# A change to a kernel

A Trainium2 kernel in Tile. Each change is traced through the code before it is run; then its result is given, and at the end why.

## The inputs

From the reference program:

~~~python
D_MODEL = 1024
BATCH = 1
SEQ = 512
DEPTH = 1
DEC_BATCH = 8
DEC_SEQ = 1
PAST_LEN = 4096
PAGE_SIZE = 128
D_POOL = D_MODEL // 2
POOL_WINDOWS = (2, 4, 8, 16)
POOL_GROUPS = len(POOL_WINDOWS)
POOL_GW = D_POOL // POOL_GROUPS
POOL_STATE = max(POOL_WINDOWS) - 1
D_RNN = D_MODEL
RNN_HEADS = 8
RNN_HD = D_RNN // RNN_HEADS
CONV_WIDTH = 4
LRU_C = 8.0
D_CHUNK = D_MODEL // 2
CHUNK = 128
CHUNK_GROUPS = 4
CHUNK_GW = D_CHUNK // CHUNK_GROUPS
N_BRANCH = 3
D_FF = 3 * D_MODEL
FFN_CONV = 3
EPS = 1e-6
IN_COLS = D_POOL + 2 * D_RNN + 2 * D_CHUNK + N_BRANCH * D_MODEL
IN_SPLITS = (D_POOL, D_POOL + D_RNN, D_POOL + 2 * D_RNN, D_POOL + 2 * D_RNN + 2 * D_CHUNK)
kernel_name = 'hybrid_pool_rglru_chunkmlp_decode_step'
_first_inputs = setup_inputs
_narrow_inputs = setup_inputs
~~~

The reference program's inputs, by name, type and shape:

~~~text
x_prompt: float32 [1, 512, 1024]
x_sample: float32 [8, 1, 1024]
state_pool: float32 [1, 8, 15, 512]
state_rnn_conv: float32 [1, 8, 3, 1024]
state_rnn_h: float32 [1, 8, 1024]
state_ffn_conv: float32 [1, 8, 2, 3072]
norm1_g: float32 [1, 1024]
w_in: float32 [1, 1024, 6656]
pool_w: float32 [1, 4, 128, 128]
pool_scale: float32 [1, 512]
rnn_conv_w: float32 [1, 4, 1024]
rnn_conv_b: float32 [1, 1024]
lru_wa: float32 [1, 8, 128, 128]
lru_ba: float32 [1, 1024]
lru_wx: float32 [1, 8, 128, 128]
lru_bx: float32 [1, 1024]
lru_lambda: float32 [1, 1024]
chunk_vnorm_g: float32 [1, 512]
chunk_ws: float32 [1, 4, 128, 128]
chunk_bs: float32 [1, 4, 128]
w_pa: float32 [1, 512, 1024]
w_pb: float32 [1, 1024, 1024]
w_pc: float32 [1, 512, 1024]
w_o: float32 [1, 1024, 1024]
norm2_g: float32 [1, 1024]
ffn_wg: float32 [1, 1024, 3072]
ffn_wu: float32 [1, 1024, 3072]
ffn_conv_w: float32 [1, 3, 3072]
ffn_conv_b: float32 [1, 3072]
ffn_wd: float32 [1, 3072, 1024]
final_norm_g: float32 [1024]
~~~

## The kernel

This version passes the check below. Lines that stand in the diff are not repeated here, as marked.

~~~python
# ... lines 1 to 4 stand in the diff
import concourse.tile as tile
from concourse import mybir
from concourse._compat import with_exitstack
F32 = mybir.dt.float32
F32R = mybir.dt.float32r
AF = mybir.ActivationFunctionType
ALU = mybir.AluOpType
PSUM = bass.MemoryType.PSUM
P = 128
D = 1024
SEQ = 512
NS = 8
T = SEQ + NS
TH = T // 2
KD = D // P
DP = 512
DC = 512
FF = 3 * D
# ... lines 23 to 29 stand in the diff
_PARAMS = [
    ("g1", 8), ("rcw", 32), ("rcb", 8), ("ba", 8), ("bx", 8), ("lam", 8), ("psc", 4), ("gv", 4),
    ("g2", 8), ("fcw", 72), ("fcb", 24), ("gf", 8), ("ws0", 4), ("bs0", 4),
]
PCOL, _o = {}, 0
for _n, _c in _PARAMS:
    PCOL[_n] = (_o, _c)
    _o += _c
NPAR = _o
S_H, S_RC, S_FF, S_PL = 0, 64, 64 + 192, 64 + 192 + 384
NSTATE = S_PL + 480
@with_exitstack
def trunk_kernel(ctx: ExitStack, tc: tile.TileContext, t: dict, o: dict):
    nc = tc.nc
    v, s, g, te = nc.vector, nc.scalar, nc.gpsimd, nc.tensor
    const = ctx.enter_context(tc.tile_pool(name="const", bufs=1))
    wp = ctx.enter_context(tc.tile_pool(name="wp", bufs=2))
    ap_ = ctx.enter_context(tc.tile_pool(name="act", bufs=1))
    pp = ctx.enter_context(tc.tile_pool(name="pp", bufs=4, space=PSUM))
    ctx.enter_context(tc.manual_schedule())
    def A(name, dt=F32, w=T):
        return ap_.tile([P, 536], dt, name=name, tag="a", bufs=NA)[:, :w]
    def PS(name):
        return pp.tile([P, 2, 512], F32, name=name, tag="ps")
    def acc(ps):
        return ps[:, :, :TH]
    def two(x):
# ... lines 57 to 227 stand in the diff
        v.scalar_tensor_tensor(l, x, sc_, f(h), op0=ALU.mult, op1=ALU.subtract)
        return h, l
    def square_add(a, x, name):
        q = A(name)
        s.activation(q, x, AF.Square)
        if a is None:
# ... lines 234 to 281 stand in the diff
        def conv():
            y = A(f"bc{j}")
            d["bc"] = y
            s.activation(y[:, :SEQ], ext[:, 0:SEQ], AF.Identity, scale=pc("rcw", j), bias=pc("rcb", j))
            for r in range(1, 4):
                v.scalar_tensor_tensor(y[:, :SEQ], ext[:, r:r + SEQ], pc("rcw", 8 * r + j), y[:, :SEQ],
# ... lines 288 to 318 stand in the diff
            h = A(f"h{j}")
            hs[j] = h
            v.tensor_tensor_scan(h[:, :SEQ], a[:, :SEQ], b[:, :SEQ], 0.0, op0=ALU.mult, op1=ALU.add)
# ... lines 322 to 426 stand in the diff
    def vtrans(c):
        ps = PS("vt")
        for k in range(4):
            te.transpose(ps[:, 0, k * P:(k + 1) * P], vt[k][:, c * P:(c + 1) * P], ident)
        vtok[c] = A(f"vtok{c}", w=512)
        s.activation(vtok[c], ps[:, 0, :], AF.Copy)
    def vmix(k):
        ps = PS("vm")
        for c in range(4):
            te.matmul(ps[:, 0, c * P:(c + 1) * P], vtok[c][:, k * P:(k + 1) * P], wsT[:, k, :], start=True, stop=True)
        m = A(f"mix{k}")
# ... lines 438 to 554 stand in the diff
}
def _layout(w):
    w = {k: np.asarray(a) for k, a in w.items()}
    con = np.ascontiguousarray
    def feat(a):
        return np.moveaxis(a.reshape(*a.shape[:-1], -1, P), -1, 0)
    def cols(a, nk, cw):
        n = a.shape[1] // cw
# ... lines 563 to 579 stand in the diff
    spread = lambda a: np.broadcast_to(a[None], (P, 4))
    r["par"] = con(np.concatenate([
        feat(w["norm1_g"][0]), feat(w["rnn_conv_w"][0]).reshape(P, 32), feat(w["rnn_conv_b"][0]),
        feat(w["lru_ba"][0]), feat(w["lru_bx"][0]), feat(w["lru_lambda"][0]), feat(w["pool_scale"][0]),
        feat(w["chunk_vnorm_g"][0]), feat(w["norm2_g"][0]), feat(w["ffn_conv_w"][0]).reshape(P, 72),
        feat(w["ffn_conv_b"][0]), feat(w["final_norm_g"]), spread(w["chunk_ws"][0][:, 0, 0]),
        spread(w["chunk_bs"][0][:, 0]),
    ], 1))
    sp, sr, sh, sf = (w[n][0] for n in ("state_pool", "state_rnn_conv", "state_rnn_h", "state_ffn_conv"))
    r["sts"] = con(np.concatenate([
        feat(sh).transpose(0, 2, 1).reshape(P, 64), feat(sr).transpose(0, 3, 2, 1).reshape(P, 192),
        feat(sf).transpose(0, 3, 2, 1).reshape(P, 384), feat(sp).transpose(0, 3, 1, 2).reshape(P, 480),
    ], 1))
    r["state_pool"], r["state_rnn_conv"], r["state_ffn_conv"] = con(sp), con(sr), con(sf)
    return r
def _results(r):
    y = r["y"].transpose(2, 1, 0).reshape(T, D)
    out, so = {}, 0
    for n, a, b in (("pool", 4, 23), ("rc", 8, 11), ("h", 8, 9), ("ff", 24, 10), ("cv", 4, 8)):
        q = r["small"][:, so:so + a * b].reshape(P, a, b)
        out[n] = q.transpose(2, 1, 0).reshape(b, a * P)
        so += a * b
    def state(n, rows, old):
        q = out[n]
        new = np.concatenate([r[old], q[rows:, None, :]], 1) if old else q[rows:]
        return q[None, None, :rows], new[None]
    pool = state("pool", 15, "pool_old")
    rconv = state("rc", 3, "rconv_old")
    ffn = state("ff", 2, "ffn_old")
    con = np.ascontiguousarray
    return tuple(con(a) for a in (
        y[None, :SEQ], y[SEQ:, None], *pool, *rconv, out["h"][None, :1], out["h"][None, 1:], *ffn,
        out["cv"][None, :, None, :],
    ))
def kernel(**inputs):
    import concourse.bacc as _bacc
    import concourse.tile as _tile
    from concourse.bass_utils import run_bass_kernel_spmd as _run
    nc = _bacc.Bacc("TRN2", target_bir_lowering=False, num_devices=1)
    arrays = {f"in_{n}": a for n, a in _layout(inputs).items()}
    t = {n[3:]: nc.dram_tensor(n, a.shape, F32, kind="ExternalInput").ap() for n, a in arrays.items()}
    o = {n: nc.dram_tensor(f"out_{n}", shape, F32, kind="ExternalOutput").ap() for n, shape in _OUTS.items()}
    with _tile.TileContext(nc) as tc:
        trunk_kernel(tc, t, o)
    r = _run(nc, [arrays], core_ids=[0])
    return _results({n: r.results[0][f"out_{n}"] for n in _OUTS})
~~~

## The check

Each version is built for the chip and then run in the instruction-level simulator with its race detector on. The run must end, and the outputs must be finite and agree with the reference within bounds. A version can fail by a data race, a semaphore race, a deadlock, NaN or inf, wrong values, a read of memory that it has not written, or a refusal by the build. The simulator fills memory that was never written with NaN and refuses most reads of bytes that still belong to an earlier tile. Tile gives a tile its slot at its first write; tiles of one tag take their slots in the order in which the code first writes them, while other ready work may be reordered; a deadlock over slots is found when the kernel is built.

## Change 1, to the kernel above

~~~diff
--- before.py
+++ after.py
@@ -1,4 +1,3 @@
-from collections import deque
 from contextlib import ExitStack
 import numpy as np
 import concourse.bass as bass
@@ -23,7 +22,6 @@
 MF = FF // P
 HALF = MF // 2
 KW = 6
-CW = 256
 EPS = 1e-6
 WINDOWS = (2, 4, 8, 16)
 T_A, T_BX, T_BG, T_U, T_V, T_GA, T_GB, T_GC = 0, 4, 12, 20, 24, 28, 36, 44
@@ -57,171 +55,162 @@
         return x.rearrange("p (h c) -> p h c", h=2)
     def f(x):
         return x.bitcast(F32)
-    xT = []
-    for k in range(KD):
-        x = A(f"x{k}")
-        nc.sync.dma_start(x, t["x"][:, k, :])
-        xT.append(x)
+    xT = [A(f"x{k}") for k in range(KD)]
     par = const.tile([P, NPAR], F32, name="par")
     nc.scalar.dma_start(par, t["par"])
     sts = const.tile([P, NSTATE], F32, name="sts")
-    nc.gpsimd.dma_start(sts, t["sts"])
     wsT = const.tile([P, 4, P], F32, name="wsT")
-    nc.gpsimd.dma_start(wsT, t["wsT"])
     bsb = const.tile([P, 4, P], F32, name="bsb")
-    nc.gpsimd.dma_start(bsb.rearrange("p g i -> p (g i)"), t["bs"].partition_broadcast(P))
     def pc(n, i=0, m=1):
         c = PCOL[n][0] + i
         return par[:, c:c + m]
-    chunks = []
     class Chunk:
-        def __init__(self, src, nk, cols):
-            self.src, self.nk, self.cols, self.n = src, nk, cols, nk * cols
-            chunks.append(self)
-        def load(self):
-            self.raw = wp.tile([P, 2048], F32, name="raw", bufs=3)
-            nc.sync.dma_start(self.raw[:, :self.n], self.src)
-        def split(self, parts=1):
-            self.h = wp.tile([P, 2048], F32R, name="wh", bufs=3)
-            self.l = wp.tile([P, 2048], F32R, name="wl", bufs=3)
-            st = self.n // parts
-            for i in range(parts):
-                q = slice(i * st, (i + 1) * st)
-                s.activation(self.h[:, q], self.raw[:, q], AF.Copy)
-                v.tensor_sub(self.l[:, q], self.raw[:, q], f(self.h[:, q]))
-        def w(self, k, c):
-            a = k * self.cols + c * P
-            return self.h[:, a:a + P], self.l[:, a:a + P]
-    def mm(ps, w, x, first, last):
+        def __init__(self, src, nk, nt=1, tag="", size=1024):
+            self.src, self.nk, self.nt, self.tag, self.size = src, nk, nt, tag, size
+            self.n = nk * nt * P
+        def load(self, parts=(0, None)):
+            if not hasattr(self, "raw"):
+                self.raw = wp.tile([P, self.size], F32, name="raw" + self.tag, bufs=2 if self.tag else RAW)
+            q = slice(parts[0] * P, parts[1] * P if parts[1] else self.n)
+            nc.sync.dma_start(self.raw[:, q], self.src[:, q])
+        def high(self, parts=(0, None)):
+            if not hasattr(self, "h"):
+                self.h = wp.tile([P, self.size], F32R, name="wh" + self.tag, bufs=2 if self.tag else HS)
+            q = slice(parts[0] * P, parts[1] * P if parts[1] else self.n)
+            s.activation(self.h[:, q], self.raw[:, q], AF.Copy)
+        def low(self, parts=(0, None)):
+            if not hasattr(self, "l"):
+                self.l = wp.tile([P, self.size], F32R, name="wl" + self.tag, bufs=2 if self.tag else LS)
+            q = slice(parts[0] * P, parts[1] * P if parts[1] else self.n)
+            v.tensor_sub(self.l[:, q], self.raw[:, q], f(self.h[:, q]))
+        def w(self, k, a=0):
+            c = (k * self.nt + a) * P
+            return self.h[:, c:c + P], self.l[:, c:c + P]
+    def mm(ps, w, x, first, last, halves=(0, 1)):
         ops = ((w[0], x[0]), (w[0], x[1]), (w[1], x[0]))
         for n, (ww, xx) in enumerate(ops):
-            for h in range(2):
+            for h in halves:
                 te.matmul(ps[:, h, :TH], ww, xx[:, h * TH:(h + 1) * TH],
                           start=first and n == 0, stop=last and n == 2)
-    bg = deque()
-    def run_bg(n):
-        for _ in range(n):
-            if bg:
-                bg.popleft()()
-    nxt = [0, 0]
-    def prefetch(i):
-        while nxt[0] <= min(i + 3, len(chunks) - 1):
-            chunks[nxt[0]].load()
-            nxt[0] += 1
-        while nxt[1] <= min(i + 1, len(chunks) - 1):
-            chunks[nxt[1]].split(4 if nxt[1] == 0 else 1)
-            nxt[1] += 1
-    def proj(c, X, post, nbg=3, late=0):
-        i = chunks.index(c)
-        prefetch(i)
-        nt, nk = c.cols // P, c.nk
-        if late:
-            pss = [PS("pj") for _ in range(nt)]
-            for a in range(nt):
-                for k in range(nk - late):
-                    mm(pss[a], c.w(k, a), X[k], k == 0, False)
-            for a in range(nt):
-                for k in range(nk - late, nk):
-                    mm(pss[a], c.w(k, a), X[k], False, k == nk - 1)
-                post(a, pss[a])
-                run_bg(nbg)
-        else:
-            for a in range(nt):
-                ps = PS("pj")
-                for k in range(nk):
-                    mm(ps, c.w(k, a), X[k], k == 0, k == nk - 1)
-                post(a, ps)
-                run_bg(nbg)
-    c_lru = Chunk(t["lru"], 16, P)
-    c_bx = [Chunk(t["w_in"][(T_BX + 2 * i) // 2], KD, CW) for i in range(4)]
-    chunks.remove(c_lru)
-    chunks.insert(2, c_lru)
-    c_a = [Chunk(t["w_in"][(T_A + 2 * i) // 2], KD, CW) for i in range(2)]
-    c_pw = Chunk(t["pool_w"], 4, P)
-    c_ga, c_pa, c_v, c_u, c_gc, c_pc = [], [], [], [], [], []
-    for i in range(4):
-        c_ga.append(Chunk(t["w_in"][(T_GA + 2 * i) // 2], KD, CW))
-        c_pa.append(Chunk(t["w_pa"][i], 4, CW))
-    for i in range(2):
-        c_v.append(Chunk(t["w_in"][(T_V + 2 * i) // 2], KD, CW))
-    for i in range(2):
-        c_u.append(Chunk(t["w_in"][(T_U + 2 * i) // 2], KD, CW))
-    for i in range(4):
-        c_gc.append(Chunk(t["w_in"][(T_GC + 2 * i) // 2], KD, CW))
-        c_pc.append(Chunk(t["w_pc"][i], 4, CW))
-    c_bg = [Chunk(t["w_in"][(T_BG + 2 * i) // 2], KD, CW) for i in range(4)]
-    c_gb = [Chunk(t["w_in"][(T_GB + 2 * i) // 2], KD, CW) for i in range(4)]
-    c_pb = [Chunk(t["w_pb"][i], KD, CW) for i in range(4)]
-    c_wo = [Chunk(t["w_o"][i], KD, CW) for i in range(4)]
-    c_ff = []
-    for p in range(2):
-        gu, dn = [], []
-        for i in range(HALF // 2):
-            gu.append((Chunk(t["wg"][p * HALF // 2 + i], KD, CW), Chunk(t["wu"][p * HALF // 2 + i], KD, CW)))
-        for i in range(4):
-            dn.append([Chunk(t["wd"][p, i, q], KW, CW) for q in range(2)])
-        c_ff.append((gu, dn))
-    chunks[0].load()
-    chunks[1].load()
-    nxt[0] = 2
+    now = [0.0]
+    later = []
+    def after(n, fn):
+        later.append((now[0] + n, len(later) + done[0], fn))
+    done = [0]
+    def run_later(until):
+        while later and min(later)[0] <= until:
+            e = min(later)
+            later.remove(e)
+            done[0] += 1
+            e[2]()
+    def chain(n, fns):
+        for i, fn in enumerate(fns):
+            if fn:
+                after(n + i, fn)
+    jobs, order = [], []
+    def job(parts, post, pre=None, halves=(0, 1)):
+        jobs.append((parts, post, pre, halves))
+        for c, _, _ in parts:
+            if c not in order:
+                order.append(c)
+    def run_jobs():
+        ahead = [(LOADS, "raw", Chunk.load), (HLEAD, "h", Chunk.high), (LLEAD, "l", Chunk.low)]
+        at = [0] * 3
+        for parts, post, pre, halves in jobs:
+            if pre:
+                pre()
+            i = max(order.index(c) for c, _, _ in parts)
+            for n, (lead, what, fn) in enumerate(ahead):
+                while at[n] <= min(i + lead, len(order) - 1):
+                    if not hasattr(order[at[n]], what):
+                        fn(order[at[n]])
+                    at[n] += 1
+            ps = PS("pj")
+            n, tot = 0, sum(c.nk for c, _, _ in parts)
+            for c, a, X in parts:
+                for k in range(c.nk):
+                    mm(ps, c.w(k, a), X(k), n == 0, n == tot - 1, halves)
+                    n += 1
+            now[0] += tot / 8 * len(halves) / 2
+            post(ps)
+            run_later(now[0] + 1e-6)
+        run_later(1e9)
+    def win(i):
+        return Chunk(t["w_in"][i], KD)
+    c_lru = [Chunk(t["lru"][i], 4, 1, "q", 512) for i in range(4)]
+    c_pw = Chunk(t["pool_w"], 4, 1, "q", 512)
     ones = const.tile([P, 1], F32, name="ones")
     g.memset(ones, 1.0)
     ident = const.tile([P, P], F32, name="ident")
     g.memset(ident, 1.0)
     g.affine_select(out=ident, in_=ident, compare_op=ALU.is_equal, fill=0.0, base=0,
                     pattern=[[-1, P]], channel_multiplier=1)
-    g.affine_select(out=wsT, in_=wsT, compare_op=ALU.is_ge, fill=0.0, base=0,
-                    pattern=[[0, 4], [1, P]], channel_multiplier=-1)
-    rc = const.tile([P, 16], F32, name="rc")
-    g.iota(rc, pattern=[[1, 16]], base=1, channel_multiplier=0, allow_small_or_imprecise_dtypes=True)
-    v.reciprocal(rc, rc)
+    onesr = const.tile([P, P], F32R, name="onesr")
+    v.tensor_copy(onesr, ones.to_broadcast([P, P]))
     small = const.tile([P, 4 * 23 + 8 * 11 + 8 * 9 + 24 * 10 + 4 * 8], F32, name="small")
     so, views = 0, {}
     for n, a, b in (("pool", 4, 23), ("rc", 8, 11), ("h", 8, 9), ("ff", 24, 10), ("cv", 4, 8)):
         views[n] = small[:, so:so + a * b].rearrange("p (a b) -> p a b", b=b)
         so += a * b
+    rc = const.tile([P, 16], F32, name="rc")
     hb = const.tile([P, 16], F32, name="hb")
-    v.tensor_scalar_mul(hb, par[:, PCOL["ba"][0]:PCOL["ba"][0] + 16], 0.5)
     sp2 = const.tile([P, 8], F32, name="sp2")
-    lam = pc("lam", 0, 8)
     sc = [const.tile([P, 8], F32, name=f"sc{i}") for i in range(4)]
-    v.tensor_scalar_mul(sc[0], lam, -1.0)
-    v.tensor_tensor(sc[1], sc[0], lam, op=ALU.max)
-    s.activation(sc[2], sc[1], AF.Exp, scale=-1.0)
-    v.tensor_scalar_add(sc[1], sc[2], 2.0)
-    v.reciprocal(sc[3], sc[1])
-    v.tensor_mul(sc[1], sc[2], sc[3])
-    v.tensor_mul(sc[2], sc[1], sc[1])
-    v.tensor_scalar(sc[3], sc[2], 1.0 / 17, 1.0 / 15, op0=ALU.mult, op1=ALU.add)
-    for n in (13, 11, 9, 7, 5, 3, 1):
-        v.tensor_mul(sc[3], sc[3], sc[2])
-        v.tensor_scalar_add(sc[3], sc[3], 1.0 / n)
-    v.tensor_mul(sc[3], sc[3], sc[1])
-    v.tensor_scalar(sc[0], sc[0], 0.0, 2.0, op0=ALU.max, op1=ALU.mult)
-    v.scalar_tensor_tensor(sp2, sc[3], 4.0, sc[0], op0=ALU.mult, op1=ALU.add)
+    rst = const.tile([P, 8, NS], F32, name="rst")
+    fst = const.tile([P, MF, NS], F32, name="fst")
+    cx = const.tile([P, MF, NS], F32, name="cx")
     rcs = sts[:, S_RC:S_FF].rearrange("p (j r b) -> p j r b", j=8, r=3)
     ffs = sts[:, S_FF:S_PL].rearrange("p (m r b) -> p m r b", m=MF, r=2)
     pls = sts[:, S_PL:].rearrange("p (g b r) -> p g b r", g=4, b=NS)
     h0s = sts[:, S_H:S_RC].rearrange("p (j b) -> p j b", b=NS)
-    def state_conv(name, n, taps, st, w, b):
-        r = const.tile([P, n, NS], F32, name=name)
-        x = const.tile([P, n, NS], F32, name=name + "x")
+    def state_conv(r, n, taps, st, w, b):
         bc = lambda q: q.unsqueeze(2).to_broadcast([P, n, NS])
         for i in range(taps):
-            d = r if i == 0 else x
+            d = r if i == 0 else cx[:, :n]
             g.tensor_tensor(d, st[:, :, i, :], bc(pc(w, i * n, n)), op=ALU.mult)
-            g.tensor_tensor(r, r, x if i else bc(pc(b, 0, n)), op=ALU.add)
-        return r
-    rst = state_conv("rst", 8, 3, rcs, "rcw", "rcb")
-    fst = state_conv("fst", MF, 2, ffs, "fcw", "fcb")
-    nc.gpsimd.dma_start(o["pool_old"], t["state_pool"][:, 1:, :])
-    nc.gpsimd.dma_start(o["rconv_old"], t["state_rnn_conv"][:, 1:, :])
-    nc.gpsimd.dma_start(o["ffn_old"], t["state_ffn_conv"][:, 1:, :])
+            g.tensor_tensor(r, r, d if i else bc(pc(b, 0, n)), op=ALU.add)
+    def constants():
+        nc.gpsimd.dma_start(sts, t["sts"])
+        nc.gpsimd.dma_start(wsT, t["wsT"])
+        nc.gpsimd.dma_start(bsb.rearrange("p g i -> p (g i)"), t["bs"].partition_broadcast(P))
+        g.iota(rc, pattern=[[1, 16]], base=1, channel_multiplier=0, allow_small_or_imprecise_dtypes=True)
+        g.affine_select(out=wsT, in_=wsT, compare_op=ALU.is_ge, fill=0.0, base=0,
+                        pattern=[[0, 4], [1, P]], channel_multiplier=-1)
+        state_conv(rst, 8, 3, rcs, "rcw", "rcb")
+        state_conv(fst, MF, 2, ffs, "fcw", "fcb")
+        nc.gpsimd.dma_start(o["pool_old"], t["state_pool"][:, 1:, :])
+        nc.gpsimd.dma_start(o["rconv_old"], t["state_rnn_conv"][:, 1:, :])
+        nc.gpsimd.dma_start(o["ffn_old"], t["state_ffn_conv"][:, 1:, :])
+    def softplus():
+        lam = pc("lam", 0, 8)
+        v.reciprocal(rc, rc)
+        v.tensor_scalar_mul(hb, par[:, PCOL["ba"][0]:PCOL["ba"][0] + 16], 0.5)
+        v.tensor_scalar_mul(sc[0], lam, -1.0)
+        v.tensor_tensor(sc[1], sc[0], lam, op=ALU.max)
+        s.activation(sc[2], sc[1], AF.Exp, scale=-1.0)
+        v.tensor_scalar_add(sc[1], sc[2], 2.0)
+        v.reciprocal(sc[3], sc[1])
+        v.tensor_mul(sc[1], sc[2], sc[3])
+        v.tensor_mul(sc[2], sc[1], sc[1])
+        v.tensor_scalar(sc[3], sc[2], 1.0 / 17, 1.0 / 15, op0=ALU.mult, op1=ALU.add)
+        for n in (13, 11, 9, 7, 5, 3, 1):
+            v.tensor_mul(sc[3], sc[3], sc[2])
+            v.tensor_scalar_add(sc[3], sc[3], 1.0 / n)
+        v.tensor_mul(sc[3], sc[3], sc[1])
+        v.tensor_scalar(sc[0], sc[0], 0.0, 2.0, op0=ALU.max, op1=ALU.mult)
+        v.scalar_tensor_tensor(sp2, sc[3], 4.0, sc[0], op0=ALU.mult, op1=ALU.add)
     def hilo(x, name):
         h, l = A(name + "h", F32R), A(name + "l", F32R)
         s.activation(h, x, AF.Copy)
         v.tensor_sub(l, x, f(h))
         return h, l
+    def hilos(xs, names):
+        r = [(A(n + "h", F32R), A(n + "l", F32R)) for n in names]
+        for x, (h, _) in zip(xs, r):
+            s.activation(h, x, AF.Copy)
+        for x, (h, l) in zip(xs, r):
+            v.tensor_sub(l, x, f(h))
+        return r
     def hilo_scaled(x, sc_, name):
         h, l = A(name + "h", F32R), A(name + "l", F32R)
         s.activation(h, x, AF.Copy, scale=sc_)
@@ -234,48 +223,53 @@
             return q
         v.tensor_add(a, a, q)
         return a
-    def rstd_small(sums, d, name):
-        ps = PS(name + "p")
-        for q in range(5):
-            c0 = q * P if q < 4 else T - P
-            for n, sm in enumerate(sums):
-                te.matmul(ps[:, 0, q:q + 1], sm[:, c0:c0 + P], ones, start=n == 0, stop=n == len(sums) - 1)
-        w = [const.tile([P, 8], F32, name=f"{name}{i}")[:, :5] for i in range(4)]
-        v.tensor_scalar(w[0], ps[:, 0, :5], 1.0 / d, EPS, op0=ALU.mult, op1=ALU.add)
+    def rstd_small(sums, d, name, c0=0, n=5, m=T // 5):
+        ps = PS(name + "p")[:m, 0, :n]
+        for i, sm in enumerate(sums):
+            for q in range(n):
+                te.matmul(ps[:, q:q + 1], sm[:, c0 + q * m:c0 + q * m + m], ones,
+                          start=i == 0, stop=i == len(sums) - 1)
+        w = [const.tile([P, 8], F32, name=f"{name}{i}")[:m, :n] for i in range(4)]
+        v.tensor_scalar(w[0], ps, 1.0 / d, EPS, op0=ALU.mult, op1=ALU.add)
         s.activation(w[1], w[0], AF.Sqrt)
         v.reciprocal(w[2], w[1])
         v.tensor_mul(w[3], w[2], w[2])
         v.tensor_mul(w[3], w[3], w[0])
         v.tensor_scalar(w[3], w[3], -0.5, 1.5, op0=ALU.mult, op1=ALU.add)
         v.tensor_mul(w[2], w[2], w[3])
-        return w[2]
-    def rstd_bcast(sums, d, name):
-        r = rstd_small(sums, d, name)
+        rh = const.tile([P, 8], F32R, name=f"{name}h")[:m, :n]
+        v.tensor_copy(rh, w[2])
+        v.tensor_sub(w[3], w[2], f(rh))
+        r = []
+        for i, x in enumerate((f(rh), w[3])):
+            dg = A(f"{name}d{i}", F32R)[:m, :n * m]
+            v.tensor_tensor(dg.rearrange("p (n m) -> p n m", n=n), ident[:m, :m].unsqueeze(1).to_broadcast([m, n, m]),
+                            x.unsqueeze(2).to_broadcast([m, n, m]), op=ALU.mult)
+            r.append(dg)
+        return r, m, n * m
+    def rstd_psum(r, name):
+        r, m, tot = r
         ps = PS(name + "b")
-        for q in range(4):
-            te.matmul(ps[:, 0, q * P:(q + 1) * P], r[:, q:q + 1].to_broadcast([P, P]), ident, start=True, stop=True)
-        te.matmul(ps[:, 1, :NS], r[:, 4:5].to_broadcast([P, P]), ident[:, P - NS:], start=True, stop=True)
+        for i, dg in enumerate(r):
+            for h in range(tot // TH):
+                te.matmul(ps[:, h, :TH], onesr[:m, :], dg[:, h * TH:(h + 1) * TH], start=i == 0, stop=i == 1)
+        return ps
+    def rstd_bcast(r, name):
         out = A(name + "r")
-        s.activation(out[:, :SEQ], ps[:, 0, :], AF.Copy)
-        s.activation(out[:, SEQ:], ps[:, 1, :NS], AF.Copy)
+        s.activation(two(out), acc(rstd_psum(r, name)), AF.Copy)
         return out
-    xg = []
-    a1 = None
-    for k in range(KD):
-        xg.append(hilo_scaled(xT[k], pc("g1", k), f"xg{k}_"))
-        if k == 0:
-            prefetch(0)
-    xn = []
-    rs1 = []
-    def norm1_stats():
-        a = None
+    xg, xn, rs1 = [], [], []
+    first = [win(T_BX + j) for j in range(8)]
+    order += first[:2]
+    sq1 = [None]
+    def norm1_sums():
         for k in range(KD):
-            a = square_add(a, xT[k], f"xq{k}")
-        rs1.append(rstd_bcast([a], D, "n1"))
-    def norm1_apply(k):
-        y = A(f"xs{k}")
-        v.scalar_tensor_tensor(y, xT[k], pc("g1", k), rs1[0], op0=ALU.mult, op1=ALU.mult)
-        xn.append(hilo(y, f"xn{k}_"))
+            sq1[0] = square_add(sq1[0], xT[k], f"xq{k}")
+    def norm1_apply(ks):
+        ys = [A(f"xs{k}") for k in ks]
+        for y, k in zip(ys, ks):
+            v.scalar_tensor_tensor(y, xT[k], pc("g1", k), rs1[0], op0=ALU.mult, op1=ALU.mult)
+        xn.extend(hilos(ys, [f"xn{k}_" for k in ks]))
     hs = [None] * 8
     def lru(j, ext):
         d = {}
@@ -288,31 +282,44 @@
                                        op0=ALU.mult, op1=ALU.add)
             v.scalar_tensor_tensor(y[:, SEQ:], ext[:, 3 + SEQ:], pc("rcw", 24 + j), rst[:, j, :],
                                    op0=ALU.mult, op1=ALU.add)
+            if j % 2 == 0:
+                c_lru[j // 2].load()
         def split():
             d["x"] = hilo(d["bc"], f"bc{j}_")
+            if j % 2 == 0:
+                c_lru[j // 2].high()
+                c_lru[j // 2].low()
         def gates():
             for n, off in (("r", 0), ("i", 8)):
                 ps = PS("lru")
-                mm(ps, c_lru.w(off + j, 0), d["x"], True, True)
+                mm(ps, c_lru[j // 2].w(2 * (j % 2) + off // 8), d["x"], True, True)
                 y = A(f"{n}{j}")
                 s.activation(two(y), acc(ps), AF.Tanh, scale=0.5, bias=hb[:, off + j:off + j + 1])
                 d[n] = y
+            th = d["r"]
+            s.activation(th, th, AF.Tanh, scale=sp2[:, j:j + 1], bias=sp2[:, j:j + 1])
         def decay():
             th, u = d["r"], d["i"]
-            s.activation(th, th, AF.Tanh, scale=sp2[:, j:j + 1], bias=sp2[:, j:j + 1])
             v.scalar_tensor_tensor(u, u, 1.0, d["bc"], op0=ALU.add, op1=ALU.mult)
             q = A(f"q{j}")
             d["q"] = q
-            v.tensor_scalar_add(q, th, 1.0)
-        def recip():
-            v.reciprocal(d["q"], d["q"])
+            v.tensor_scalar(th, th, 0.0, None, op0=ALU.max)
+            s.activation(q, th, AF.Identity, bias=ones)
+        def recip0():
+            v.reciprocal(d["q"][:, :TH], d["q"][:, :TH])
+        def recip1():
+            v.reciprocal(d["q"][:, TH:], d["q"][:, TH:])
         def coef():
             q, u, th = d["q"], d["i"], d["r"]
             v.tensor_mul(u, u, q)
             v.tensor_mul(q, q, th)
             v.tensor_scalar(q, q, -2.0, 1.0, op0=ALU.mult, op1=ALU.add)
-        def root():
-            s.activation(d["r"], d["r"], AF.Sqrt)
+            roots.append((th, scan))
+            if j % 2:
+                for x, _ in roots:
+                    s.activation(x, x, AF.Sqrt)
+                chain(1, [fn for _, fn in roots])
+                roots.clear()
         def scan():
             a, b, sq = d["q"], d["i"], d["r"]
             v.tensor_mul(b, b, sq)
@@ -322,105 +329,125 @@
             v.tensor_mul(h[:, SEQ:], a[:, SEQ:], h0s[:, j, :])
             v.tensor_add(h[:, SEQ:], h[:, SEQ:], b[:, SEQ:])
             v.tensor_copy(views["h"][:, j, :], h[:, SEQ - 1:])
-        return conv, split, gates, decay, recip, coef, root, scan
-    for i, c in enumerate(c_bx):
-        def post(a, ps, i=i):
-            j = 2 * i + a
-            if j == 0:
-                norm1_stats()
+        return conv, split, None, gates, decay, recip0, recip1, coef
+    roots = []
+    held = {}
+    def bx_raw(j, ps):
+        ext = A(f"bx{j}", w=3 + T)
+        g.memset(ext[:, :3], 0.0)
+        s.activation(two(ext[:, 3:]), acc(ps), AF.Copy)
+        held[j] = ext
+    def bx_post(j, ps=None):
+        if ps is None:
+            ext = held.pop(j)
+            v.tensor_mul(ext[:, 3:], ext[:, 3:], rs1[0])
+        else:
             ext = A(f"bx{j}", w=3 + T)
             g.memset(ext[:, :3], 0.0)
             v.tensor_mul(two(ext[:, 3:]), acc(ps), two(rs1[0]))
-            v.tensor_copy(views["rc"][:, j, :], ext[:, SEQ:])
-            bg.extend(lru(j, ext))
-            norm1_apply(j)
-        proj(c, xg, post, nbg=0)
-    pieces = [[bg.popleft() for _ in range(8)] for _ in range(8)]
-    conv, split, gates, decay, recip, coef, root, scan = range(8)
-    order = []
-    for b in range(4):
-        js = range(2 * b, 2 * b + 2)
-        for j in js:
-            order += [(j, conv), (j, split), (j, gates), (j, decay), (j, recip), (j, coef)]
-        order.append([(j, root) for j in js])
-        order += [(j, scan) for j in js]
-    for e in order:
-        es = e if isinstance(e, list) else [e]
-        bg.append(lambda es=es: [pieces[j][n]() for j, n in es])
+        v.tensor_copy(views["rc"][:, j, :], ext[:, SEQ:])
+        chain(max(0, int(LRU0 + LRUS * j) - now[0]), lru(j, ext))
+    def bx_job(j):
+        def post(ps):
+            if j < 4:
+                bx_raw(j, ps)
+            if j == 0:
+                norm1_sums()
+            elif j == 1:
+                pass
+            elif j == 2:
+                rs1.append(rstd_small([sq1[0]], D, "n1"))
+            elif j == 3:
+                rs1[0] = rstd_bcast(rs1[0], "n1")
+                norm1_apply((0, 1))
+            else:
+                bx_post(j, ps)
+                if j < 7:
+                    norm1_apply((2 * j - 6, 2 * j - 5))
+                after(1, lambda: bx_post(j - 4))
+        job([(first[j], 0, lambda k: xg[k])], post)
+    for j in range(8):
+        bx_job(j)
     ya = [None] * 4
+    pd = [None] * 4
     merged = [None] * 8
-    def pool_tile(gi, ps):
+    def pool_post(gi, ps):
         w = WINDOWS[gi]
         n = 15 + SEQ
         a = A(f"a{gi}", w=15 + T)
         g.memset(a[:, :15], 0.0)
         s.activation(two(a[:, 15:]), acc(ps), AF.Copy)
-        v.tensor_copy(views["pool"][:, gi, :], a[:, SEQ:])
         d = A(f"pd{gi}")
         st = d[:, SEQ:]
-        v.tensor_reduce(st, pls[:, gi, :, 16 - w:], axis=mybir.AxisListType.X, op=ALU.add)
-        cur, width, k = a, n, 1
-        while k < w:
-            y = A(f"ps{gi}_{k}", w=n)
-            v.tensor_add(y[:, k:n], cur[:, k:n], cur[:, :n - k]) if k == 1 else \
-                v.tensor_add(y[:, 2 * k - 1:n], cur[:, 2 * k - 1:n], cur[:, k - 1:n - k])
-            cur, k = y, 2 * k
-        v.tensor_add(st, st, a[:, 15 + SEQ:])
-        v.scalar_tensor_tensor(st, st, 1.0 / w, a[:, 15 + SEQ:], op0=ALU.mult, op1=ALU.subtract)
-        v.scalar_tensor_tensor(d[:, :SEQ], cur[:, 15:n], 1.0 / w, a[:, 15:n], op0=ALU.mult, op1=ALU.subtract)
-        v.tensor_mul(d[:, :w - 1], cur[:, 15:14 + w], rc[:, :w - 1])
-        v.tensor_sub(d[:, :w - 1], d[:, :w - 1], a[:, 15:14 + w])
-        return hilo(d, f"pd{gi}_")
-    pd = {}
-    for i, c in enumerate(c_a):
-        def post(a, ps, i=i):
-            pd[2 * i + a] = pool_tile(2 * i + a, ps)
-        proj(c, xn, post)
-    def pool_out(gi):
-        ps = PS("po")
-        mm(ps, c_pw.w(gi, 0), pd[gi], True, True)
-        h, l = A(f"ya{gi}h", F32R), A(f"ya{gi}l", F32R)
-        s.activation(two(h), acc(ps), AF.Copy, scale=pc("psc", gi))
-        v.scalar_tensor_tensor(two(l), acc(ps), pc("psc", gi), two(f(h)), op0=ALU.mult, op1=ALU.subtract)
-        ya[gi] = (h, l)
-    def gate_proj(c, gt):
-        def post(a, ps):
-            y = A("gt")
-            s.activation(two(y), acc(ps), AF.Tanh, scale=0.5)
-            gt.append(y)
-        proj(c, xn, post)
-    def merge(c, X, gt, i, first):
-        def post(a, ps):
-            y = gt[a]
-            v.scalar_tensor_tensor(two(y), two(y), 1.0, acc(ps), op0=ALU.add, op1=ALU.mult)
-            j = 2 * i + a
-            if first:
-                merged[j] = y
-            else:
-                v.tensor_add(merged[j], merged[j], y)
-        proj(c, X, post, nbg=2)
-    for i in range(4):
-        gt = []
-        gate_proj(c_ga[i], gt)
-        if i == 0:
-            prefetch(chunks.index(c_pw))
-            for gi in range(4):
-                pool_out(gi)
-        merge(c_pa[i], ya, gt, i, True)
+        def sums():
+            v.tensor_copy(views["pool"][:, gi, :], a[:, SEQ:])
+            v.tensor_reduce(st, pls[:, gi, :, 16 - w:], axis=mybir.AxisListType.X, op=ALU.add)
+            cur, k = a, 1
+            while k < w:
+                y = A(f"ps{gi}_{k}", w=n)
+                lo = 2 * k - 1
+                v.tensor_add(y[:, lo:n], cur[:, lo:n], cur[:, lo - k:n - k])
+                cur, k = y, 2 * k
+            v.tensor_add(st, st, a[:, 15 + SEQ:])
+            v.scalar_tensor_tensor(st, st, 1.0 / w, a[:, 15 + SEQ:], op0=ALU.mult, op1=ALU.subtract)
+            v.scalar_tensor_tensor(d[:, :SEQ], cur[:, 15:n], 1.0 / w, a[:, 15:n], op0=ALU.mult, op1=ALU.subtract)
+            v.tensor_mul(d[:, :w - 1], cur[:, 15:14 + w], rc[:, :w - 1])
+            v.tensor_sub(d[:, :w - 1], d[:, :w - 1], a[:, 15:14 + w])
+        def split():
+            pd[gi] = hilo(d, f"pd{gi}_")
+        def out():
+            ps = PS("po")
+            mm(ps, c_pw.w(gi), pd[gi], True, True)
+            h, l = A(f"ya{gi}h", F32R), A(f"ya{gi}l", F32R)
+            s.activation(two(h), acc(ps), AF.Copy, scale=pc("psc", gi))
+            v.scalar_tensor_tensor(two(l), acc(ps), pc("psc", gi), two(f(h)), op0=ALU.mult, op1=ALU.subtract)
+            ya[gi] = (h, l)
+        chain(1, [sums, split, None, out])
+    def pool_w():
+        c_pw.load()
+        c_pw.high()
+        c_pw.low()
+    for gi in range(4):
+        job([(win(T_A + gi), 0, lambda k: xn[k])], lambda ps, gi=gi: pool_post(gi, ps), pool_w if gi == 0 else None)
+    def gate_jobs(i0, js, gt):
+        for j in js:
+            def post(ps, j=j):
+                y = A("gt")
+                s.activation(two(y), acc(ps), AF.Tanh, scale=0.5)
+                gt[j] = y
+            job([(win(i0 + j), 0, lambda k: xn[k])], post)
+    def merge_jobs(c, i, X, gt, first):
+        for a in range(2):
+            def post(ps, j=2 * i + a):
+                y = gt.pop(j)
+                v.scalar_tensor_tensor(two(y), two(y), 1.0, acc(ps), op0=ALU.add, op1=ALU.mult)
+                if first:
+                    merged[j] = y
+                else:
+                    v.tensor_add(merged[j], merged[j], y)
+            job([(c, a, lambda k: X[k])], post)
+    def branch(i0, src, X, lead, first):
+        gt = {}
+        cs = [Chunk(src[i], 4, 2) for i in range(4)]
+        gate_jobs(i0, range(lead), gt)
+        for i in range(4):
+            gate_jobs(i0, range(lead + 2 * i, min(8, lead + 2 * i + 2)), gt)
+            merge_jobs(cs[i], i, X, gt, first)
+    branch(T_GA, t["w_pa"], ya, GLEAD, True)
     vt = [None] * 4
     vst = [None]
-    for i, c in enumerate(c_v):
-        def post(a, ps, i=i):
-            k = 2 * i + a
-            vt[k] = A(f"v{k}")
-            s.activation(two(vt[k]), acc(ps), AF.Gelu_apprx_tanh)
-            vst[0] = square_add(vst[0], vt[k], f"vq{k}")
-        proj(c, xn, post)
     vtok = [None] * 4
     yc = [None] * 4
     mix = {}
-    def vnorm():
-        r = rstd_bcast([vst[0]], DC, "nv")
+    us = {}
+    def v_post(k, ps):
+        vt[k] = A(f"v{k}")
+        s.activation(two(vt[k]), acc(ps), AF.Gelu_apprx_tanh)
+        vst[0] = square_add(vst[0], vt[k], f"vq{k}")
+    def vnorm_a():
+        vst[0] = rstd_small([vst[0]], DC, "nv")
+    def vnorm_b():
+        r = rstd_bcast(vst[0], "nv")
         for k in range(4):
             v.scalar_tensor_tensor(vt[k], vt[k], pc("gv", k), r, op0=ALU.mult, op1=ALU.mult)
             v.tensor_copy(views["cv"][:, k, :], vt[k][:, SEQ:])
@@ -438,117 +465,149 @@
         v.tensor_tensor(m[:, :SEQ].rearrange("p (c i) -> p c i", c=4), ps[:, 0, :].rearrange("p (c i) -> p c i", c=4),
                         bsb[:, k:k + 1, :].to_broadcast([P, 4, P]), op=ALU.add)
         v.tensor_scalar(m[:, SEQ:], vt[k][:, SEQ:], pc("ws0", k), pc("bs0", k), op0=ALU.mult, op1=ALU.add)
-        mix[k] = m
-    us = {}
-    for i, c in enumerate(c_u):
-        def post(a, ps, i=i):
-            k = 2 * i + a
-            u = A(f"u{k}")
-            s.activation(two(u), acc(ps), AF.Gelu_apprx_tanh)
-            us[k] = u
-            if k == 0:
-                vnorm()
-            if k == 1:
-                for q in range(4):
-                    vtrans(q)
-            if k == 2:
-                for q in range(4):
-                    vmix(q)
-            if k >= 2:
-                for q in ((0, 1, 2) if k == 2 else (3,)):
-                    v.tensor_mul(us[q], us[q], mix[q])
-                    yc[q] = hilo(us[q], f"yc{q}_")
-        proj(c, xn, post)
-    for i in range(4):
-        gt = []
-        gate_proj(c_gc[i], gt)
-        merge(c_pc[i], yc, gt, i, False)
-    run_bg(len(bg))
+        v.tensor_mul(us[k], us[k], m)
+    def u_post(k, ps):
+        us[k] = A(f"u{k}")
+        s.activation(two(us[k]), acc(ps), AF.Gelu_apprx_tanh)
+    def yc_split(k):
+        yc[k] = hilo(us[k], f"yc{k}_")
+    def v_last(ps):
+        v_post(3, ps)
+        chain(1, [
+            vnorm_a, vnorm_b, None, lambda: (vtrans(0), vtrans(1)), lambda: (vtrans(2), vtrans(3)),
+            lambda: (vmix(0), vmix(1)), lambda: (vmix(2), vmix(3), yc_split(0), yc_split(1)),
+            lambda: (yc_split(2), yc_split(3)),
+        ])
+    for k in range(4):
+        job([(win(T_V + k), 0, lambda k: xn[k])], v_last if k == 3 else lambda ps, k=k: v_post(k, ps))
+    for k in range(4):
+        job([(win(T_U + k), 0, lambda k: xn[k])], lambda ps, k=k: u_post(k, ps))
+    branch(T_GC, t["w_pc"], yc, CLEAD, False)
     yb = [None] * 8
-    for i, c in enumerate(c_bg):
-        def post(a, ps, i=i):
-            j = 2 * i + a
-            y = A(f"bg{j}")
-            s.activation(two(y), acc(ps), AF.Gelu_apprx_tanh)
-            v.tensor_mul(y, y, hs[j])
-            yb[j] = hilo(y, f"yb{j}_")
-        proj(c, xn, post)
-    gts = []
-    for i in range(4):
-        gate_proj(c_gb[i], gts)
     mg = [None] * 8
-    for i in range(4):
-        def post(a, ps, i=i):
-            j = 2 * i + a
-            y = gts[j]
-            v.scalar_tensor_tensor(two(y), two(y), 1.0, acc(ps), op0=ALU.add, op1=ALU.mult)
-            v.tensor_add(y, y, merged[j])
-            mg[j] = hilo_scaled(y, 0.5, f"mg{j}_")
-        proj(c_pb[i], yb, post)
+    gb = {}
+    def bg_post(j, ps):
+        y = A(f"bg{j}")
+        s.activation(two(y), acc(ps), AF.Gelu_apprx_tanh)
+        v.tensor_mul(y, y, hs[j])
+        yb[j] = hilo(y, f"yb{j}_")
+    def pb_post(j, ps):
+        y = gb[j]
+        v.scalar_tensor_tensor(two(y), two(y), 1.0, acc(ps), op0=ALU.add, op1=ALU.mult)
+        v.tensor_add(y, y, merged[j])
+        mg[j] = hilo_scaled(y, 0.5, f"mg{j}_")
+    for j in range(8):
+        job([(win(T_BG + j), 0, lambda k: xn[k])], lambda ps, j=j: bg_post(j, ps))
+    gate_jobs(T_GB, range(8), gb)
+    for j in range(8):
+        job([(Chunk(t["w_pb"][j], KD), 0, lambda k: yb[k])], lambda ps, j=j: pb_post(j, ps))
     xg2 = [None] * 8
     x1 = xT
     st2 = [None]
-    for i in range(4):
-        def post(a, ps, i=i):
-            j = 2 * i + a
+    def wo_post(j, ps):
+        v.tensor_add(two(x1[j]), acc(ps), two(x1[j]))
+        xg2[j] = hilo_scaled(x1[j], pc("g2", j), f"x1{j}_")
+        st2[0] = square_add(st2[0], x1[j], f"x1q{j}")
+    for j in range(8):
+        job([(Chunk(t["w_o"][j], KD), 0, lambda k: mg[k])], lambda ps, j=j: wo_post(j, ps))
+    rs2 = [None]
+    st3 = [None, None]
+    root = const.tile([P, 1], F32, name="root")
+    fy = {}
+    def fg_post(m, ps):
+        ext = A(f"fg{m}", w=2 + T)
+        g.memset(ext[:, :2], 0.0)
+        if rs2[0] is None:
+            s.activation(two(ext[:, 2:]), acc(ps), AF.Copy)
+            return ext
+        v.tensor_mul(two(ext[:, 2:]), acc(ps), two(rs2[0]))
+        fg_rest(m, ext)
+    def fg_rest(m, ext):
+        v.tensor_copy(views["ff"][:, m, :], ext[:, SEQ:])
+        y = A(f"fc{m}")
+        s.activation(y[:, :SEQ], ext[:, :SEQ], AF.Identity, scale=pc("fcw", m), bias=pc("fcb", m))
+        for r in range(1, 3):
+            v.scalar_tensor_tensor(y[:, :SEQ], ext[:, r:r + SEQ], pc("fcw", r * MF + m), y[:, :SEQ],
+                                   op0=ALU.mult, op1=ALU.add)
+        v.scalar_tensor_tensor(y[:, SEQ:], ext[:, 2 + SEQ:], pc("fcw", 2 * MF + m), fst[:, m, :],
+                               op0=ALU.mult, op1=ALU.add)
+        s.activation(y, y, AF.Gelu_apprx_tanh)
+        v.tensor_mul(y, y, rs2[0])
+        fy[m] = y
+    def g_post(m, ps):
+        ext = fg_post(m, ps)
+        if m == 0:
+            held[0] = ext
+            n2[0] = rstd_small([st2[0]], D, "n2")
+        elif m == 1:
+            rs2[0] = rstd_bcast(n2[0], "n2")
+            for i, x in enumerate((held.pop(0), ext)):
+                v.tensor_mul(x[:, 2:], x[:, 2:], rs2[0])
+                fg_rest(i, x)
+    n2 = [None]
+    hh = [None] * MF
+    def u2_post(m, ps):
+        y = fy.pop(m)
+        v.tensor_mul(two(y), acc(ps), two(y))
+        hh[m] = hilo(y, f"h{m}_")
+    def dn_post(p, j, ps, halves):
+        if len(halves) == 2:
             v.tensor_add(two(x1[j]), acc(ps), two(x1[j]))
-            xg2[j] = hilo_scaled(x1[j], pc("g2", j), f"x1{j}_")
-            st2[0] = square_add(st2[0], x1[j], f"x1q{j}")
-        proj(c_wo[i], mg, post, late=1 if i == 0 else 0)
-    rs2 = [None]
-    st3 = [None]
-    for p, (gu, dn) in enumerate(c_ff):
-        hh = [None] * HALF
-        for i, (cg, cu) in enumerate(gu):
-            gr = []
-            def post_g(a, ps, i=i):
-                m = p * HALF + 2 * i + a
-                if rs2[0] is None:
-                    rs2[0] = rstd_bcast([st2[0]], D, "n2")
-                ext = A(f"fg{m}", w=2 + T)
-                g.memset(ext[:, :2], 0.0)
-                v.tensor_mul(two(ext[:, 2:]), acc(ps), two(rs2[0]))
-                v.tensor_copy(views["ff"][:, m, :], ext[:, SEQ:])
-                y = A(f"fc{m}")
-                s.activation(y[:, :SEQ], ext[:, :SEQ], AF.Identity, scale=pc("fcw", m), bias=pc("fcb", m))
-                for r in range(1, 3):
-                    v.scalar_tensor_tensor(y[:, :SEQ], ext[:, r:r + SEQ], pc("fcw", r * MF + m), y[:, :SEQ],
-                                           op0=ALU.mult, op1=ALU.add)
-                v.scalar_tensor_tensor(y[:, SEQ:], ext[:, 2 + SEQ:], pc("fcw", 2 * MF + m), fst[:, m, :],
-                                       op0=ALU.mult, op1=ALU.add)
-                s.activation(y, y, AF.Gelu_apprx_tanh)
-                v.tensor_mul(y, y, rs2[0])
-                gr.append(y)
-            def post_u(a, ps, i=i):
-                y = gr[a]
-                v.tensor_mul(two(y), acc(ps), two(y))
-                hh[2 * i + a] = hilo(y, f"h{2 * i + a}_")
-            proj(cg, xg2, post_g, late=1 if p == 0 and i == 0 else 0)
-            proj(cu, xg2, post_u)
-        for i, (ca, cb) in enumerate(dn):
-            prefetch(chunks.index(ca))
-            pss = [PS("dn") for _ in range(2)]
-            for a in range(2):
-                for k in range(KW):
-                    mm(pss[a], ca.w(k, a), hh[k], k == 0, False)
-            prefetch(chunks.index(cb))
-            for a in range(2):
-                j = 2 * i + a
-                for k in range(KW):
-                    mm(pss[a], cb.w(k, a), hh[KW + k], False, k == KW - 1)
-                v.tensor_add(two(x1[j]), acc(pss[a]), two(x1[j]))
-                if p == 1:
-                    if j < 7:
-                        st3[0] = square_add(st3[0], x1[j], f"x2q{j}")
-                    else:
-                        last = square_add(None, x1[j], f"x2q{j}")
-                    s.activation(x1[j], x1[j], AF.Copy, scale=pc("gf", j))
-    nc.scalar.dma_start(o["small"], small)
-    r3 = rstd_bcast([st3[0], last], D, "n3")
-    for j in range(8):
-        v.tensor_mul(x1[j], x1[j], r3)
-        (nc.sync if j % 2 == 0 else nc.scalar).dma_start(o["y"][:, j, :], x1[j])
-NA = 56
+            if p == 1:
+                if j == 0:
+                    nc.scalar.dma_start(o["small"], small)
+                    s.activation(root, ones, AF.Sqrt)
+                st3[0] = square_add(st3[0], x1[j], f"x2q{j}")
+            return
+        h = halves[0]
+        c = slice(h * TH, h * TH + TH)
+        v.tensor_add(x1[j][:, c], ps[:, h, :TH], x1[j][:, c])
+        q = A(f"x2q{j}{h}")
+        s.activation(q[:, c], x1[j][:, c], AF.Square)
+        if j < 7:
+            v.tensor_add(st3[0][:, c], st3[0][:, c], q[:, c])
+        else:
+            if h == 0:
+                after(TAIL[0], lambda: st3.__setitem__(1, rstd_small([st3[0], q], D, "n30", 0, 4, TH // 4)))
+                after(TAIL[1], lambda: last(0))
+            else:
+                st3[1] = rstd_small([st3[0], q], D, "n31", TH, 4, TH // 4)
+                last(1)
+    def last(h):
+        ps = rstd_psum(st3[1], f"n3{h}")
+        c = slice(h * TH, h * TH + TH)
+        for j in range(8):
+            v.scalar_tensor_tensor(x1[j][:, c], x1[j][:, c], pc("gf", j), ps[:, 0, :TH], op0=ALU.mult, op1=ALU.mult)
+            (nc.sync if j % 2 == 0 else nc.scalar).dma_start(o["y"][:, j, c], x1[j][:, c])
+    for p in range(2):
+        for i in range(HALF // 2):
+            for m in (p * HALF + 2 * i, p * HALF + 2 * i + 1):
+                job([(Chunk(t["wg"][m], KD), 0, lambda k: xg2[k])], lambda ps, m=m: g_post(m, ps))
+            for m in (p * HALF + 2 * i, p * HALF + 2 * i + 1):
+                job([(Chunk(t["wu"][m], KD), 0, lambda k: xg2[k])], lambda ps, m=m: u2_post(m, ps))
+        cs = [[(Chunk(t["wd"][p, j, q], KW), 0, lambda k, o=p * HALF + q * KW: hh[o + k]) for q in range(2)]
+              for j in range(8)]
+        n = 8 if p == 0 else 6
+        for js, halves in ((range(n), (0, 1)), (range(n, 8), (0,)), (range(n, 8), (1,))):
+            for j in js:
+                job(cs[j], lambda ps, p=p, j=j, halves=halves: dn_post(p, j, ps, halves), None, halves)
+    c0 = order[0]
+    for k in range(KD):
+        if k % 2 == 0:
+            c0.load((k, k + 2))
+        nc.sync.dma_start(xT[k], t["x"][:, k, :])
+    order[1].load()
+    for k in range(KD):
+        if k % 2 == 0:
+            c0.high((k, k + 2))
+            c0.low((k, k + 2))
+        xg.append(hilo_scaled(xT[k], pc("g1", k), f"xg{k}_"))
+    after(1, constants)
+    after(4, softplus)
+    run_jobs()
+NA, RAW, HS, LS, LOADS, HLEAD, LLEAD = 56, 5, 5, 4, 4, 3, 2
+LRU0, LRUS, GLEAD, CLEAD = 8, 3, 4, 4
+TAIL = (0.5, 1.0)
 _SMALL = 4 * 23 + 8 * 11 + 8 * 9 + 24 * 10 + 4 * 8
 _OUTS = {
     "y": (P, KD, T), "small": (P, _SMALL), "pool_old": (NS, 14, DP), "rconv_old": (NS, 2, D), "ffn_old": (NS, 1, FF),
@@ -563,17 +622,17 @@
         return con(a.reshape(nk, P, n, cw).transpose(2, 1, 0, 3).reshape(n, P, nk * cw))
     x = np.concatenate([w["x_prompt"][0], w["x_sample"][:, 0]], 0)
     r = {"x": con(x.T.reshape(KD, P, T).transpose(1, 0, 2))}
-    r["w_in"] = cols(w["w_in"][0], KD, CW)
-    r["w_pa"] = cols(w["w_pa"][0], 4, CW)
-    r["w_pb"] = cols(w["w_pb"][0], KD, CW)
-    r["w_pc"] = cols(w["w_pc"][0], 4, CW)
-    r["w_o"] = cols(w["w_o"][0], KD, CW)
-    r["wg"] = cols(w["ffn_wg"][0], KD, CW)
-    r["wu"] = cols(w["ffn_wu"][0], KD, CW)
-    wd = w["ffn_wd"][0].reshape(2, 2, KW, P, 4, CW)
-    r["wd"] = con(wd.transpose(0, 4, 1, 3, 2, 5).reshape(2, 4, 2, P, KW * CW))
+    r["w_in"] = cols(w["w_in"][0], KD, P)
+    r["w_pa"] = cols(w["w_pa"][0], 4, 2 * P)
+    r["w_pb"] = cols(w["w_pb"][0], KD, P)
+    r["w_pc"] = cols(w["w_pc"][0], 4, 2 * P)
+    r["w_o"] = cols(w["w_o"][0], KD, P)
+    r["wg"] = cols(w["ffn_wg"][0], KD, P)
+    r["wu"] = cols(w["ffn_wu"][0], KD, P)
+    wd = w["ffn_wd"][0].reshape(2, 2, KW, P, 4, 2 * P)
+    r["wd"] = con(wd.transpose(0, 4, 1, 3, 2, 5).reshape(2, 8, 2, P, KW * P))
     lru = np.stack([w["lru_wa"][0], w["lru_wx"][0]])
-    r["lru"] = con(lru.transpose(2, 0, 1, 3).reshape(P, 2048))
+    r["lru"] = con(lru.reshape(2, 4, 2, P, P).transpose(1, 3, 2, 0, 4).reshape(4, P, 512))
     r["pool_w"] = con(w["pool_w"][0].transpose(1, 0, 2).reshape(P, 512))
     r["wsT"] = con(w["chunk_ws"][0].transpose(2, 0, 1))
     r["bs"] = con(w["chunk_bs"][0].reshape(512))
~~~

### Trace

1. The diff, in order.
 - Imports and constants: `deque` and `CW` go.
 - `Chunk` changes to 128-column tiles of [P,1024], with pool tags raw/wh/wl (5/5/4 slots) and "q" tags (2 slots each of 512 columns).
 - `proj` and `bg` become `job`, `after`, `chain` and `run_jobs`, driven by the counter `now`.
 - Constants, `state_conv` and `softplus` move into delayed functions; `cx`, `onesr` and `root` are new.
 - `rstd_small` uses 104 or 65 partitions and diagonal tiles; `rstd_psum` uses `onesr`.
 - The lru, pool, v/u, gate, merge and FFN posts are rewritten over tag "a" (`NA` = 56) and tag "ps" (4 slots of two banks).
 - The down projection is split into halves at the end, with a new tail.
 - `_layout`: widths become `P` or `2 * P`; `wd` and `lru` are reordered.

2. SBUF space. Tag a: 56 x 2144 = 120064 bytes. Weights: 14 x 4096 + 6 x 2048 = 69632. Constants: par 800, sts 4480, wsT and bsb 4096, ident and onesr 1024, small 2096, fst and cx 1536, rst 256, the rstd tiles 800, and about 300 more. The total is near 205100. The Trainium skill gives about 208 KiB usable, 212992 bytes. It fits. PSUM is 4 slots of two banks, all eight banks.

3. `later` holds tuples `(time, seq, fn)`. Would equal keys compare functions? `seq` is `len(later) + done[0]`, the count of entries created so far, which is unique. That closes.

4. `rstd_small`: n=5, m=104 covers 520 tokens. `dg` is [104,520], written before `te.matmul(ps[:, h, :TH], onesr[:m, :], ...)` reads it; each half is 260 columns, within one bank. For n=4, m=65 the total is 260, so one half. The two accumulations lie in different banks, each with its own start. The shapes hold.

5. `lru` layout: `reshape(2, 4, 2, P, P).transpose(1, 3, 2, 0, 4)` gives [pair, row, head in pair, gate, column]. The index `2 * (j % 2) + off // 8` picks head then gate. It agrees.

6. `wd` layout: `reshape(2, 2, KW, P, 4, 2 * P)` transposed by (0,4,1,3,2,5) is (p, 4, q, P, KW, 256). It is then reshaped to `(2, 8, 2, P, KW * P)`. One (i,q) block holds 128 x 1536 = 196608 elements, and one j of the new shape holds 2 x 128 x 768 = 196608. So j means 2i+q, and the new q picks partitions 0-63 or 64-127 of the old block. `Chunk(t["wd"][p, j, q], KW)` expects column block j and K half q. The down projection would multiply wrong weights. That is a finding of wrong values, if the kernel gets to run.

7. Does tag a hold within 56 slots? First the clock. A job with eight K tiles adds 1 and a merge with four adds 0.5. bx ends at 8, pool at 12, the ga branch at 12+8+4 = 24, v at 28, u at 32; the first gc gate ends at 33.
 bx_post(j) sets conv at 8+3j. Then split is +1, gates +3, decay +4, coef +7. After an odd head's coef, `chain(1, ...)` places the two scans at +1 and +2. So head 5 has coef at 30, and scans 4 and 5 run at 31 and 32. Head 6: conv 26, gates 29, decay 30, coef 33. Head 7: conv 29, split 30, gates 32, decay 33, coef 36, scans at 37 and 38.
 `v_last` at 28 chains vnorm_a 29, vnorm_b 30, vtrans(0),(1) at 32, vtrans(2),(3) at 33, vmix(0),(1) at 34.

8. Trips. An early one, at 23: xT 8, xn 16, ya 8, gates and merged 8, hs 2, heads 2 and 3 three each, head 4 bc/h/l/r, three ext tiles: 55. It fits.
 At 30, before events: xT 8, xn 16, merged 8, hs 4 (36); heads 4 and 5 r,i,q (42); head 6 bc,r,i (45); head 7 bc (46); v 4 (50); two diagonals (52); u 2 (54). Decay trades bc for q; head 7 `split` adds two: 56. Then `rstd_bcast`: do `nvd0`, `nvd1` free first? Its matmuls are their last readers and precede the write of `nvr`, so the count goes to 54, then 55. That closes.
 At 32: u3, the gates of head 7, scan 5, and two vtok tiles peak at 56 and end at 54.

9. At 33 the gate post runs first: `y = A("gt")`, written by the Tanh. Live then: xT 8, xn 16, merged 8, hs 0-5 six, head 6 r,i,q three, head 7 bc,r,i three, v 4, u 4, vtok 2, gate 1. That is 55. Decay of head 7 reads bc last in `v.scalar_tensor_tensor(u, u, 1.0, d["bc"], ...)` before q is written, so 55 stays. vtrans(2) makes 56. vtrans(3) writes `vtok[3]`, the 57th.

10. Is any of the 56 already dead? xT is `x1`, added to by `wo_post`. xn feeds the u-to-gb jobs still to come, among them `gate_jobs(T_GB, range(8), gb)`. hs is read in `bg_post`. merged is added to in `merge_jobs` and read in `pb_post`. Heads 6 and 7 need r, i and q in `scan`. vt[k] is read by `v.tensor_scalar(m[:, SEQ:], vt[k][:, SEQ:], ...)`, us[k] by `v.tensor_mul(us[k], us[k], m)`, and the gate by its merge. None is dead.

11. Could reordered work free one? vt[k] frees only after `m` in vmix is written, and m is a later first write of the same tag whose matmuls also read `vtok[3]`. Head 6 or 7 frees only after its scan writes `h`, again a later first write. Reciprocals, coef and the square roots work in place and free nothing. us frees after yc_split, which writes new tiles. The gate and merged tiles wait for `yc`. Since tiles of one tag are first written in code order, no release can come before `vtok[3]`, and `vtok[3]` needs a release. The wait is a cycle, and it is met when the kernel is built.

12. Remaining places, briefly. The "q" weights: c_pw loads at 8 into one of two slots; lru pair 0 loads after its conv, also at 8, and pair 1 at 14. c_pw is read last by pool `out` of gi=3 at 16, and pair 0 by the gates of head 1 at 14. Pair 1's load comes at 14, when both earlier raw tiles have been split, and its `high` and `low` come at 15, after those gates, so each takes a freed slot. `constants` writes sts, rst and rc before the first convs at 8.

13. Ranking: the slot cycle of tag a at `vtok[3]` is certain on this count, 57 against 56, and is met at build time. The wrong `wd` order would show only in a run that ends. The forecast is a deadlock, with wrong values as the alternative if the kernel gets to run.

Verdict before the run: it deadlocks (chance of passing: 3 in 100).

### Result

The version deadlocked.

~~~text
DeadlockException: Deadlock detected!
Tile vtok3_2783 (needed by I-2784, InstActivation from kernel.py::459) is waiting for a slot of tag 'a' of pool 'act' (bufs=56); all of that tag's slots are held by gt_1178, gt_1266, gt_1366, gt_1449, gt_1518, gt_1601, gt_1736, gt_1827, gt_2762, h0_1676, h1_1767, h2_2119, h3_2213, h4_2605, h5_2702, i6_2428, i7_2684, q6_2524, q7_2768, r6_2419, r7_2675, u0_2409, u1_2516, u2_2601, u3_2665, v0_2113, v1_2179, v2_2273, v3_2348, vtok0_2692, vtok1_2699, vtok2_2776, x0_69, x1_70, x2_71, x3_72, x4_73, x5_74, x6_75, x7_76, xn0_h_476, xn0_l_477, xn1_h_478, xn1_l_479, xn2_h_574, xn2_l_575, xn3_h_576, xn3_l [cut]
Tile raw_3078 (needed by I-3079, InstDMACopy from kernel.py::75) is waiting for a slot of tag 'raw' (without tag= or offset=, a tile's tag is its name) of pool 'wp' (bufs=5); all of that tag's slots are held by raw_2707, raw_2785, raw_2861, raw_2945, raw_3015.
If the tiles on a line above must be live at the same time, raise bufs= for their tag or give some of them another tag.
  line 681, in kernel: with _tile.TileContext(nc) as tc:
~~~

## Trying a fix

Step 9 found it: `vtok3_2783` is the 57th tile against `bufs=56` (the holder list is cut). With the second gate and `mix0`, 59 are needed. Step 6's `wd` order, interleaved two-sum starts in `rstd_small`, and `last(0)` reading overwritten `st3[1]` also need mending.

~~~diff
--- before.py
+++ after.py
@@ -226,6 +226,6 @@
     def rstd_small(sums, d, name, c0=0, n=5, m=T // 5):
         ps = PS(name + "p")[:m, 0, :n]
-        for i, sm in enumerate(sums):
-            for q in range(n):
+        for q in range(n):
+            for i, sm in enumerate(sums):
                 te.matmul(ps[:, q:q + 1], sm[:, c0 + q * m:c0 + q * m + m], ones,
                           start=i == 0, stop=i == len(sums) - 1)
@@ -606,7 +606,7 @@
     after(4, softplus)
     run_jobs()
-NA, RAW, HS, LS, LOADS, HLEAD, LLEAD = 56, 5, 5, 4, 4, 3, 2
+NA, RAW, HS, LS, LOADS, HLEAD, LLEAD = 59, 5, 5, 4, 4, 3, 2
 LRU0, LRUS, GLEAD, CLEAD = 8, 3, 4, 4
-TAIL = (0.5, 1.0)
+TAIL = (0.5, 0.75)
 _SMALL = 4 * 23 + 8 * 11 + 8 * 9 + 24 * 10 + 4 * 8
 _OUTS = {
@@ -630,5 +630,5 @@
     r["wg"] = cols(w["ffn_wg"][0], KD, P)
     r["wu"] = cols(w["ffn_wu"][0], KD, P)
-    wd = w["ffn_wd"][0].reshape(2, 2, KW, P, 4, 2 * P)
+    wd = w["ffn_wd"][0].reshape(2, 2, KW, P, 8, P)
     r["wd"] = con(wd.transpose(0, 4, 1, 3, 2, 5).reshape(2, 8, 2, P, KW * P))
     lru = np.stack([w["lru_wa"][0], w["lru_wx"][0]])
~~~

At 34 the count reaches 59 and then falls; `yc_split(3)` needs 57. Space rises by 6432 to about 211600 of about 212,800 bytes, the main risk. Column-by-column sums keep one start from clearing another open column's bits. A half job adds 0.75 to the clock, so `last(0)` now runs before `n31` replaces `st3[1]`. Eight column blocks give `wd` the order its chunks expect. A missed tile or hidden reservation could still fail it. Chance of passing: 82 in 100.

The patched version passed the check.

The run confirms the four mends, made in three hunks, together, not each alone; the patched version was not run on a chip. The patch cures the slot fault for the check and keeps the rescheduling. It gives up 6432 bytes and the half job between `rstd_small` for `n30` and `last(0)`. `st3[1]` is still shared by both halves; with an entry for each, `last(0)` could run at any time after `rstd_small` for `n30`.

## Why change 1 failed

The rule, from the page's account of slots: a tile takes a slot of its tag at its first write, in code order, so a release that waits for a later first write cannot help. Before the change, no clock paced the LRU: `run_bg` drained all 60 entries of `bg` by the last v tile, so every scan preceded `vtrans`, and no gc gate was yet written.

On a chip. The build stops while the instructions are being ordered, so no program exists and nothing reaches a chip.

The trace in hindsight. Step 9 decided it.

Step 8's "peak at 56 and end at 54" holds: `vtok0` and `vtok1` make the peak, scan 5 follows them, and r5 frees before h5 is written.

Step 10 counts the u jobs among those still to come; they ended at 32, and it is the gc, bg and gb jobs that keep xn alive.

Step 11 is false in "Head 6 or 7 frees only after its scan writes `h`": r is last read by `v.tensor_mul(b, b, sq)`, before `h` is written. That read waits for a Sqrt that the code issues after the stuck Activation, and the message still lists `r6_2419` and `r7_2675` among the holders, so the deadlock stands.

Step 4 is incomplete: it checks shapes and banks, not the order of starts. By the Trainium skill's PSUM page a start clears the written-bits of the whole bank in the quadrants it writes, so with two sums the second matmul of the earlier columns overwrites. Step 12 passes over the tail, where `last(0)` was due after `n31` had replaced `st3[1]`.

Step 6's `wd` fault is real by the arithmetic. No run showed these three faults: the build stopped first, and the patched version mends them all.

To carry over. When a change reschedules work that shares one slot tag, count live tiles at each event of the busiest stretch against `bufs`, and ask whether any release waits on a later first write of that tag. When a loop over accumulation groups in one PSUM bank is interchanged, recheck `start`. When a delayed function reads shared state, check what overwrites it before the function's time comes.
